# A change to a kernel

A Trainium2 kernel in raw Bass. Each change is traced through the code before it is run; then its result is given, and at the end why.

## The inputs

From the reference program:

~~~python
D_MODEL = 1024
BATCH = 1
SEQ = 512
DEPTH = 2
GRID_W = 64
CTX_LEN = 256
N_MIXERS = 2
BLK = 128
WINDOW = 128
ROPE_BASE = 10000.0
EPS = 1e-6
NEG_INF = -1e30
A_HEADS = 16
A_KV_HEADS = 4
A_GROUP = A_HEADS // A_KV_HEADS
A_HEAD_DIM = 64
A_WIDTH = A_HEADS * A_HEAD_DIM
A_KV_WIDTH = A_KV_HEADS * A_HEAD_DIM
A_IN = A_WIDTH + 2 * A_KV_WIDTH + A_WIDTH
B_HEADS = 16
B_NOPE = 64
B_ROPE = 32
B_V = 64
B_Q_RANK = 256
B_KV_RANK = 128
B_WIDTH = B_HEADS * B_V
B_IN = B_Q_RANK + B_KV_RANK + B_ROPE + B_WIDTH
CHUNK = 64
HEAD_DIM = 64
ROPE_THETA = 10000.0
A_Q_HEADS = (D_MODEL // 2) // HEAD_DIM
A_KV_HEADS_2 = A_Q_HEADS // 4
A_WINDOW = 128
A_PREV_CHUNKS = A_WINDOW // CHUNK
B_KEY_DIM = 128
B_VAL_DIM = 128
B_HEADS_2 = (D_MODEL // 2) // B_VAL_DIM
B_BLOCK = 32
C_HEADS = D_MODEL // HEAD_DIM
C_PREV_CHUNKS = 8
REL_CLIP = 128
D_FF = 2816
CONV_WIDTH = 3
A_Q_DIM = A_Q_HEADS * HEAD_DIM
A_KV_DIM = A_KV_HEADS_2 * HEAD_DIM
B_QK_DIM = B_HEADS_2 * B_KEY_DIM
ODD_IN = 3 * C_DIM
def setup_inputs(seed=0):
    out = dict(first_inputs(seed))
    for name, value in second_inputs(seed + 1).items():
        if name != "x":
            out[name + "_2"] = value
    return out
def setup_inputs(seed=0):
    import zlib
    import numpy as np
    out = dict(_drawn_inputs(seed))
    spreads = {}
    factors = {'norm_g_0': 4.621,
     'a_sinks_0': 8.0,
     'norm_g_1': 7.003,
     'b_q_norm_1': 8.0,
     'b_kv_norm_1': 4.59,
     'even_sinks_2': 8.0,
     'hgrn_norm_w_2': 3.477,
     'ffn_conv_b_2': 3.54}
    for name, (base, spread) in spreads.items():
        noise = np.random.default_rng([zlib.crc32(name.encode()), seed]).standard_normal(out[name].shape)
        drawn = base * np.exp(spread * noise) if base else spread * noise
        out[name] = __import__('jax').numpy.asarray(drawn.astype(out[name].dtype))
    for name, factor in factors.items():
        out[name] = (out[name] * factor).astype(out[name].dtype)
    return out
~~~

## The kernel

This version passes the check below. Parts that the changes do not touch are left out, as marked.

~~~python
from contextlib import ExitStack
import numpy as np
import concourse.bass as bass
from concourse import mybir
F32 = mybir.dt.float32
BF16 = mybir.dt.bfloat16
F32R = mybir.dt.float32r
U8 = mybir.dt.uint8
U32 = mybir.dt.uint32
ALU = mybir.AluOpType
ACT = mybir.ActivationFunctionType
AX_X = mybir.AxisListType.X
P = 128
D = 1024
KC = D // P
S = 512
C = 256
R = S + C
NT = S // P
# ... lines 20 to 24 left out
HD = 64
SLOT = 1024
RAW = 3
SPLIT = 3
# ... lines 29 to 35 left out
VCOL = {}
# ... lines 37 to 41 left out
class Signal:
    def __init__(self, sem, name, values, final):
        self.sem, self.name, self.values, self.final, self.n = sem, name, values, final, 0
    def mark(self, *key):
        self.n += 1
        self.values[(self.name, key)] = self.n
        return self.sem, 1
    def __getitem__(self, key):
# ... lines 50 to 52 left out
        return self.sem, self.values.get((self.name, key), 1)
def build(nc, d, out, band_dram, values, final):
    ctx = ExitStack()
    with ctx:
        def sb(name, shape, dt=F32):
            return ctx.enter_context(nc.sbuf_tensor(name, shape, dt))
        def signal(name):
            return Signal(ctx.enter_context(nc.semaphore(name)), name, values, final)
        ps = ctx.enter_context(nc.psum_tensor("ps", [P, 8, 512], F32))
        base = {"free": 0}
        overlays = []
        def over(name, offset, floats, dt=F32):
            with nc.sbuf_tensor("pad_" + name, [P, max(offset, 1)], F32) if offset else ExitStack():
                with nc.sbuf_tensor(name, [P, floats], dt) as t:
                    overlays.append(offset + floats)
                    return t
        AR = 12288
        SQR = AR + 18688
        HH = over("HH", 0, KC * R, F32R)[:, :].rearrange("p (k r) -> p k r", r=R)
        HL = over("HL", KC * R, KC * R, F32R)[:, :].rearrange("p (k r) -> p k r", r=R)
# ... lines 73 to 82 left out
        SQ = over("SQ", SQR, 2 * R)[:, :].rearrange("p (a b) -> p a b", b=R)
# ... lines 84 to 87 left out
        TMP = over("TMP", SQR, 4 * 512)[:, :].rearrange("p (a b) -> p a b", b=512)
        VR = over("VR", SQR, 4 * P)[:, :].rearrange("p (t c) -> p t c", c=P)
        HM = over("HM", SQR + 512, P)
        MROW = over("MROW", SQR + 3 * 512, 256)
        maskf = over("maskf", SQR + 1024, 512)[:, :]
        def arena_r(name, offset, n, width=S):
            return over(name, AR + offset, n * width, F32R)[:, :].rearrange("p (k r) -> p k r", r=width)
        a_oh, a_ol = arena_r("a_oh", 0, 8, R), arena_r("a_ol", 10752, 8, R)
        e_oh = [arena_r("e_oh0", 0, 4), arena_r("e_oh1", 7680, 4)]
# ... lines 97 to 110 stand in the diff
        f_h, f_l = arena_r("f_h", 0, 10), arena_r("f_l", 5120, 10)
        ctx.enter_context(nc.sbuf_tensor("regions", [P, max(overlays)], F32))
        XC = sb("XC", [P, KC, R])
        raww = sb("raww", [P, RAW, SLOT])
        WH = sb("WH", [P, SPLIT, SLOT], F32R)
        with nc.sbuf_tensor("PT2", [P, 6 * S], F32) as t:
            PT = [PT0, PT1, t[:, :].rearrange("p (b q) -> p b q", q=S)]
        WL = sb("WL", [P, SPLIT, SLOT], F32R)
# ... lines 119 to 159 left out
        landed = [ctx.enter_context(nc.semaphore(f"landed{i}")) for i in range(RAW)]
        vecs_in = ctx.enter_context(nc.semaphore("vecs_in"))
        consts_in = ctx.enter_context(nc.semaphore("consts_in"))
        ada_in = [ctx.enter_context(nc.semaphore(f"ada_in{i}")) for i in range(4)]
        rows_in = ctx.enter_context(nc.semaphore("rows_in"))
        ext_in = ctx.enter_context(nc.semaphore("ext_in"))
        rope_in = [ctx.enter_context(nc.semaphore(f"rope_in{i}")) for i in range(3)]
        band_in = [ctx.enter_context(nc.semaphore(f"band_in{i}")) for i in range(2)]
        grow_in = ctx.enter_context(nc.semaphore("grow_in"))
        heads_in = ctx.enter_context(nc.semaphore("heads_in"))
        stored = ctx.enter_context(nc.semaphore("stored"))
        def chain(eng, step, ins):
            ins.then_inc(*step.mark(step.n))
            eng.wait_ge(step.sem, step.n)
# ... lines 174 to 236 left out
        split_at = {key: n for n, key in enumerate(split_keys)}
# ... lines 238 to 248 left out
        def ahead(act, key, more):
            upto = min(split_at[key] + more, len(split_keys) - 1)
            while split_done[0] <= upto:
                k = split_keys[split_done[0]]
                if split_done[0] >= SPLIT:
                    act.wait_ge(*grouped[values.get(("last use", split_keys[split_done[0] - SPLIT]), ())])
                landed_wait(act, k)
                nc.scalar.activation(parts_of(k)[0], raw_slot(k), ACT.Copy).then_inc(*split_hi.mark(k))
                split_done[0] += 1
# ... lines 258 to 271 left out
        def t_bank(key):
            b = TB[turn["t"] % len(TB)]
            turn["t"] += 1
            values[("bank", key)] = b
# ... lines 276 to 281 stand in the diff
            ks = list(ks)
            for k in ks:
# ... lines 284 to 298 left out
        def summed_stat(pe, st, nt):
            claim(pe, 7, (rms_made, (st,)))
            for src, ready, k in ((ACC, summed[st, 6], 0), (SQ[:, 1, :], squared[st, 7], 1)):
                pe.wait_ge(*ready)
# ... lines 303 to 312 left out
        def norm_act(act, st, nk, src, ready, rows):
            for k in range(nk):
                act.wait_ge(*ready(k))
# ... lines 316 to 366 left out
        def late_parts_act(act, st, ready, w):
            for k in range(8):
                act.wait_ge(*ready(k))
# ... lines 370 to 375 left out
            nc.scalar.activation(TMP[:, 0, :], bank(("ss", st)), ACT.Copy).then_inc(*act_out.mark("ss", st))
        def late_root_act(act, st, first):
# ... lines 378 to 382 left out
            nc.scalar.activation(R2B, bank(("rinv", st, 0)), ACT.Copy).then_inc(*act_out.mark("r2", st))
# ... lines 384 to 417 left out
            tl = A["jobs"][r]["tiles"][i]
            n = 2 * (A["at"](r, i) % 2)
            return ps[:, n:n + 2, :].rearrange("p a b -> p (a b)")[:, tl["off"]:tl["off"] + tl["n"] * P]
        def att_scores(pe, A, r, i):
# ... lines 422 to 426 left out
            if A.get("score_wait"):
# ... lines 428 to 495 left out
            for g, (first, blks, eng) in enumerate(A["jobs"][r]["tiles"][i]["lots"]):
# ... lines 497 to 503 left out
        def att_keep(eng_name, A, r, i):
            for g, (first, blks, eng) in enumerate(A["jobs"][r]["tiles"][i]["lots"]):
# ... lines 506 to 510 left out
                if A["pt_free"](r) > 0:
                    e.wait_ge(*pv_made[A["name"], A["pt_free"](r)])
# ... lines 513 to 517 left out
                else:
                    nc.scalar.activation(dst, src, ACT.Copy).then_inc(*pt_act.mark(*key))
        def att_pv(pe, A, r, q0, q1):
# ... lines 521 to 525 left out
                        for g, (first, blks, eng) in enumerate(A["jobs"][h]["tiles"][i]["lots"]):
                            pe.wait_ge(*(pt_dve if eng == "dve" else pt_act)[A["name"], h, i, g])
            for q in range(q0, q1):
                for h in (r - 1, r):
                    blk, a, z, v = A["jobs"][h]["pv"][q]
                    p0 = HD * (h % 2)
                    at, q0_ = A["pt"](h)
                    ins = nc.tensor.matmul(ps[p0:p0 + HD, 7, a:z], v, PT[at][:, blk, q0_ + a:q0_ + z], start=(q == 0),
                                           stop=(q == n - 1), skip_group_check=True)
            if q1 == n:
                ins.then_inc(*pv_made.mark(A["name"], r))
# ... lines 537 to 552 left out
        def att_dve(dve, A):
            for t in range(A["steps"]):
# ... lines 555 to 562 left out
                if t in A["keep_at"]:
                    q = A["keep_at"][t]
                    dve.wait_ge(*pv_made[A["name"], q])
# ... lines 566 to 570 left out
        def att_act(act, A):
            for t in range(A["steps"]):
# ... lines 573 to 578 left out
                if t in A.get("ahead_at", {}):
                    ahead(act, A["ahead_at"][t], 0)
                if t in A["spread_at"]:
# ... lines 582 to 587 stand in the diff
                    q = A["spread_at"][t]
                    g = A["gate"](A["jobs"][q])
                    pool.wait_ge(*bc_made[A["name"], q])
# ... lines 591 to 596 stand in the diff
            p0, q2 = HD * hh, A["q2"][m % 2]
            if m >= 2:
                n = A["per"] * (m - 1) - 1
                act.wait_ge(*scores_made[A["name"], n, A["jobs"][n]["nq"] - 1])
            nc.scalar.activation(q2[p0:p0 + HD, hh, :], A["q"][p0:p0 + HD, m, :], ACT.Copy)\
                .then_inc(*act_out.mark("q2", A["name"], m, hh))
        def pair_q_low(dve, A, m, hh):
            p0, q2 = HD * hh, A["q2"][m % 2]
            dve.wait_ge(*act_out["q2", A["name"], m, hh])
            nc.vector.tensor_tensor(q2[HD - p0:2 * HD - p0, hh, :], A["q"][p0:p0 + HD, m, :],
# ... lines 607 to 616 stand in the diff
                m, s = (n - 1) // A["per"] + 1, (n - 1) % A["per"] - (A["per"] - 2)
                return (m, s) if s >= 0 and m * A["per"] < len(A["jobs"]) else (None, s)
            def act_step_(act, n, i):
                m, s = step(n)
                if m is not None and i == 0:
                    pair_q_high(act, A, m, s)
                    if s == 0 and m % 2 == 0:
                        pair_k_high(act, A, m // 2)
# ... lines 625 to 630 left out
            def wait(pe, r, i):
                if i == 0:
                    m = r // A["per"]
                    pe.wait_ge(*dve_out["q2", A["name"], m, r % 2])
                    pe.wait_ge(*dve_out["kl", A["name"], m // 2])
            A.update({"prep_act": act_step_, "prep_dve": dve_step_, "score_wait": wait})
            return A
        def first_operands(eng, A, q_part, k_part):
            q_part(eng, A, 0, 0)
            k_part(eng, A, 0)
            q_part(eng, A, 0, 1)
# ... lines 642 to 674 left out
        def rope_sum(dve, key, dsts, n):
# ... lines 676 to 678 left out
            ins.then_inc(*dve_out.mark("roped", *key))
            dve.wait_ge(*dve_out[("roped",) + key])
# ... lines 681 to 685 left out
        a_g = part(10752, 6144).rearrange("p (m r) -> p m r", r=R)
# ... lines 687 to 702 left out
        e_gb = part(13824, 2048).rearrange("p (m r) -> p m r", r=S)
# ... lines 704 to 713 left out
        def h_at(r0, nr):
            return lambda k: (HH[:, k, r0:r0 + nr], HL[:, k, r0:r0 + nr])
        LAT = [("lat", 0, S)]
        BOTH = [("lat", 0, S), ("ctx", S, C)]
        def tile(n, parts, lots, off=0):
            return {"n": n, "parts": parts, "lots": lots, "off": off}
        def a_jobs():
            jobs = []
            for m in range(8):
# ... lines 723 to 729 stand in the diff
                            for i in range(NT):
                                q = a_q2[m % 2][:, hh, i * P:(i + 1) * P]
                                lo, hi = max(i - 1, 0), min(i + 2, NT)
                                nl = hi - lo
                                parts = [(0, C, q, k[:, S:R]) for k in (kh, kl)]
                                parts += [(2 * P, nl * P, q, k[:, lo * P:hi * P]) for k in (kh, kl)]
                                if lo < i:
                                    parts.append((2 * P, P, identb[:, :], maskb[:, 0:P]))
# ... lines 738 to 751 left out
        def two_parts(dve, hi, lo, src, done):
            chain(dve, dve_step, nc.vector.tensor_copy(hi, src))
            nc.vector.tensor_tensor(lo, src, hi.bitcast(F32), ALU.subtract).then_inc(*o_made.mark(*done))
        def a_gate(job):
            m, seg = job["pair"]
            return a_g[:, m, 0:S] if seg == "lat" else a_g[:, m, S:R]
        def a_keep(dve, job, r):
            m, seg = job["pair"]
# ... lines 760 to 770 stand in the diff
                return
            r0, nr = (0, S) if seg == "lat" else (S, C)
            g = a_gate(job)
            pool.wait_ge(*dve_out["a scaled", m, seg])
            nc.gpsimd.tensor_copy(a_oh[:, m, r0:r0 + nr], g).then_inc(*pool_out.mark("a high", m, seg))
            pool.wait_ge(*pool_out["a high", m, seg])
            nc.gpsimd.tensor_tensor(a_ol[:, m, r0:r0 + nr], g, a_oh[:, m, r0:r0 + nr].bitcast(F32), ALU.subtract)\
                .then_inc(*pool_out.mark("a low", m, seg))
            pool.wait_ge(*pool_out["a low", m, seg])
# ... lines 780 to 804 left out
        def a_fill_dve(dve, t):
# ... lines 806 to 808 left out
            if r and r % KC == 0:
# ... lines 810 to 812 left out
                at = VCOL[f"ada_b_{l}"] + 8 * g
# ... lines 814 to 818 left out
            if r < len(fillers):
# ... lines 820 to 825 left out
                else:
                    dve.wait_ge(*dve_out["mrow", r - 1])
# ... lines 828 to 834 stand in the diff
                                      "pv_plan": lambda r: (3, 4) if r % 4 == 1 else (5, 2),
# ... lines 836 to 841 stand in the diff
                p0 = HD * (m % 2)
                tiles = []
# ... lines 844 to 853 left out
        def b_keep(dve, job, r):
            g = b_gate(job)
            dve.wait_ge(*gated["B", r])
            nc.vector.tensor_tensor(g, ps[:, 7, :], g, ALU.mult).then_inc(*o_made.mark("B", job["pair"]))
# ... lines 858 to 871 left out
        def b_prep_act(act, m, i):
            if i == 0:
                act.wait_ge(*grouped["bq", m])
                if m >= 2:
                    act.wait_ge(*dve_out["roped", "bq", m - 2])
                nc.scalar.activation(b_raw[0:96, m % 2, :], bank(("bq", m))[0:96, :], ACT.Copy, scale=96 ** -0.5)\
                    .then_inc(*act_out.mark("raw", "bq", m))
            elif i < 3:
                a, n = ((0, S), (S, C))[i - 1]
                act.wait_ge(*grouped["bk", m, a])
                if m >= 2:
                    act.wait_ge(*scores_made["B", m - 2, 3])
                nc.scalar.activation(b_k[0:HD, m % 2, a:a + n], bank(("bk", m, a))[0:HD, 0:n], ACT.Copy)\
                    .then_inc(*act_out.mark("bk", m, a))
        def b_prep_dve(dve, m, i):
            if i == 1:
                rope_products(dve, ("bq", m), b_raw[0:96, m % 2, :], ROPE[0:96, 0, :], ROPE[0:96, 1, :], S, swap8)
            elif i == 2:
                if m >= 2:
                    dve.wait_ge(*scores_made["B", m - 2, 3])
                rope_sum(dve, ("bq", m), [(b_q[0:96, m % 2, :], 0, 96)], S)
        def b_wait(pe, r, i):
            if i == 0:
                pe.wait_ge(*act_out["bk", r, S])
                pe.wait_ge(*dve_out["roped", "bq", r])
# ... lines 897 to 900 left out
        def e_jobs():
            jobs = []
            for m in range(4):
                for hh in range(2):
                    p0, kv = HD * hh, m // 2
                    v = lambda blk: e_v[:, blk, kv * HD:(kv + 1) * HD]
                    tiles = []
                    for i in range(NT):
# ... lines 909 to 915 stand in the diff
                    for b in range(NT):
                        pv += [(b, b * P, (b + 1) * P, v(b))]
                        if b + 1 < NT:
                            pv += [(b, (b + 1) * P, (b + 2) * P, v(b))]
                    jobs.append({"nq": NT, "tiles": tiles, "pv": pv, "sink": 16 + 2 * m + hh, "p0": p0,
                                 "pair": (m, "lat")})
            return jobs
        def scaled_parts(dve, name, job, r, hi, lo):
            dve.wait_ge(*bc_made[name, r])
            chain(dve, dve_step, nc.vector.tensor_tensor(OT, ps[:, 7, :], BC, ALU.mult))
            two_parts(dve, hi, lo, OT, (name, job["pair"]))
        def e_keep(dve, job, r):
            m = job["pair"][0]
# ... lines 929 to 934 stand in the diff
                p0 = HD * (m % 2)
                tiles = []
                for i in range(NT):
                    w = (i + 1) * P
                    parts = [(0, w, o_q2[m % 2][:, i * P:(i + 1) * P], k[m % 2][:, 0:w]) for k in (o_kh, o_kl)]
                    parts += [(0, w, flip[:, :], b[:, m % 2, 512 - w:512]) for b in (o_bh, o_bl)]
                    tiles.append(tile(i + 1, parts, [(0, list(range(i + 1)), ("dve", "act")[i % 2])]))
# ... lines 942 to 944 left out
        def o_keep(dve, job, r):
            m = job["pair"][0]
            if m:
                dve.wait_ge(*pool_out["o low", m - 1])
# ... lines 949 to 952 left out
            nc.vector.tensor_tensor(OT[:, :], ps[:, 7, :], BC[:, :], ALU.mult).then_inc(*dve_out.mark("o scaled", m))
        def o_parts_pool(pool, m):
            pool.wait_ge(*dve_out["o scaled", m])
            nc.gpsimd.tensor_copy(o_oh[:, m, :], OT[:, :]).then_inc(*pool_out.mark("o high", m))
            pool.wait_ge(*pool_out["o high", m])
            nc.gpsimd.tensor_tensor(o_ol[:, m, :], OT[:, :], o_oh[:, m, :].bitcast(F32), ALU.subtract)\
                .then_inc(*pool_out.mark("o low", m))
            pool.wait_ge(*pool_out["o low", m])
# ... lines 961 to 972 left out
        def o_prep_dve(dve, m, i):
# ... lines 974 to 979 left out
            if 0 < i < 3:
                at = (p0, o0)[i - 1]
# ... lines 982 to 985 left out
        def o_wait(pe, r, i):
            if i == 0:
                pe.wait_ge(*pool_out["band low", r])
# ... lines 989 to 998 left out
        def sync_program(sp):
# ... lines 1000 to 1007 left out
            for n, (key, src, kc, w, _) in enumerate(panels):
                if n < 2:
                    continue
                if n >= RAW:
                    last = panels[n - RAW]
                    if last[4]:
                        sp.wait_ge(*split_lo[last[0],])
                    else:
                        sp.wait_ge(*grouped[values.get(("last use", last[0]), ())])
# ... lines 1017 to 1021 left out
        def gpsimd_program(pool):
            pool.dma_start(ROPE[:, :, :], d["k_rope_a"]).then_inc(rope_in[0], 16)
            ext = ARENA[0:16, 18000:18641]
            pool.dma_start(ext[:, 384:641], d["odd_rel_bias_rev"]).then_inc(ext_in, 16)
# ... lines 1026 to 1032 left out
            pool.wait_ge(ext_in, 16)
            nc.gpsimd.tensor_copy(ext[:, 0:384], ext[:, 384:385].to_broadcast([16, 384]))\
                .then_inc(*pool_out.mark("ext"))
            pool.wait_ge(*pool_out["ext"])
            pool.dma_start(band_dram[:, 0:641], ext).then_inc(ext_in, 16)
            pool.wait_ge(ext_in, 32)
            split_low(pool, ("a_g", 7))
# ... lines 1040 to 1046 stand in the diff
            pool.wait_ge(*x_made["ao", 7, "ctx"])
            pool.dma_start(b_ukv, d["b_w_ukv_1"]).then_inc(heads_in, 16)
            pool.dma_start(b_uq, d["b_w_uq_1"].rearrange("(k p) n -> p k n", p=P)).then_inc(heads_in, 16)
            split_low(pool, ("b_g", 7))
            att_pool(pool, ATT_B)
            pool.wait_ge(*dve_out["roped", "bq", 15])
# ... lines 1053 to 1056 left out
            pool.wait_ge(*o_made["E", (3, "lat")])
# ... lines 1058 to 1064 left out
            pool.wait_ge(ext_in, 32)
# ... lines 1066 to 1068 left out
            for m in range(16):
# ... lines 1070 to 1072 left out
                nc.gpsimd.memset(o_band[64:P, m % 2, 448:512], NEG).then_inc(*pool_out.mark("band", m))
                pool.wait_ge(*pool_out["band", m])
# ... lines 1075 to 1078 left out
                nc.gpsimd.tensor_copy(o_bh[:, m % 2, :], o_band[:, m % 2, :]).then_inc(*pool_out.mark("band high", m))
                pool.wait_ge(*pool_out["band high", m])
                nc.gpsimd.tensor_tensor(o_bl[:, m % 2, :], o_band[:, m % 2, :], o_bh[:, m % 2, :].bitcast(F32),
                                        ALU.subtract).then_inc(*pool_out.mark("band low", m))
                pool.wait_ge(*pool_out["band low", m])
            o_parts_pool(pool, 6)
            pool.wait_ge(*pv_made["O", 13])
# ... lines 1086 to 1098 left out
        def split_low(pool, key):
            while low_done[0] <= split_at[key]:
                k = split_keys[low_done[0]]
                hi, lo = parts_of(k)
                pool.wait_ge(*split_hi[k,])
                landed_wait(pool, k)
                nc.gpsimd.tensor_tensor(lo, raw_slot(k), hi.bitcast(F32), ALU.subtract).then_inc(*split_lo.mark(k))
                low_done[0] += 1
        def band_row(m):
            return bass.AP(band_dram.tensor, band_dram.offset + m * 768 + 1, [[1, P], [1, 512]])
        def tensor_program(pe):
            pe.wait_ge(vecs_in, 16 * values.get("nvec", 1))
# ... lines 1111 to 1142 left out
            pe.wait_ge(consts_in, 16 * values.get("nconst", 1))
# ... lines 1144 to 1169 left out
        def lin(pe, stage, key, m, h_, segs, *reader_of, ready=None, split=True):
# ... lines 1171 to 1176 left out
            for name, r0, nr in segs:
                gk = (stage, m, name)
                b = lin_bank(gk)
# ... lines 1180 to 1186 stand in the diff
                        else:
                            ins = nc.tensor.matmul(ps[:, b, 0:nr], w[:, k, :], h_(r0, nr)(k), start=(k == 0), stop=(k == 7))
                elif split:
                    ins = split_product(ps[:, b, 0:nr], lambda k: (wh[:, k, :], wl[:, k, :]), h_(r0, nr), range(8))
                else:
# ... lines 1192 to 1198 stand in the diff
            for stage, key, m, reader_of in two:
                pe.wait_ge(*split_lo[key,])
                for name, r0, nr in segs:
                    b = lin_bank((stage, m, name))
                    claim(pe, b, reader_of(m, name))
                    outs.append((stage, key, m, name, r0, nr, b))
            for k in range(8):
                pe.wait_ge(*ready(k))
# ... lines 1207 to 1235 left out
        def mixer_a_pe(pe):
            lin_pair(pe, [("ak", ("a_k", m), m,
                           lambda m, s: (act_out, ("raw", "ak", m)) if s == "lat" else (act_out, ("akc", m)))
                          for m in range(2)], h_at, BOTH, lambda k: h_made["n0", k])
            lin_rows(pe, "av", "a_v", 0, 256, range(6), lambda t: (act_out, ("av", t)))
            for m in range(8):
                lin(pe, "aq", ("a_q", m), m, h_at, BOTH,
# ... lines 1243 to 1254 stand in the diff
                     lambda k: h_made["n1", k])
            for m in range(2):
                lin(pe, "cq", ("b_cq", m), m, h_at, LAT, lambda m, s: (act_out, ("cq", m)))
# ... lines 1258 to 1279 left out
            pe.wait_ge(*act_out["kr", "ctx"])
            pe.wait_ge(*act_out["bv", 5, 1])
            pe.wait_ge(*dve_out["bv", 5, 0])
            att_pe(pe, ATT_B)
# ... lines 1284 to 1290 stand in the diff
            for m in range(2, 4):
                lin(pe, "ef", ("e_f", m), m, h_at, LAT, lambda m, s: (dve_out, ("efr", m)))
# ... lines 1293 to 1296 left out
            for m in range(4):
                lin(pe, "eq", ("e_q", m), m, h_at, LAT, lambda m, s: (dve_out, ("raw", "eq", m)))
            lin_rows(pe, "ev", "e_v", 0, P, range(4), lambda t: (act_out, ("ev", t)))
            for m in range(4):
                lin(pe, "eqb", ("e_qb", m), m, h_at, LAT, lambda m, s: (dve_out, ("qd", m)))
            for i in range(2):
# ... lines 1303 to 1311 stand in the diff
                return lambda k: (e_oh[k // 4][:, k % 4, r0:r0 + nr], e_ol[k // 4][:, k % 4, r0:r0 + nr])
            out_lin(pe, "eo", "e_o", mixed, "s01", lambda k: o_made["E", (k, "lat")] if k < 4 else o_made["hg", k - 4])
# ... lines 1314 to 1320 stand in the diff
        g_s = GB[:, 3584:4096].rearrange("p (t n) -> p t n", n=P)
        g_o = GB[:, 4096:4608]
        g_rec = GB[:, 4608:5120]
        def hgrn_pe(pe):
            for n in range(4):
                b = lin_bank(("ket", n))
                claim(pe, b, (act_out, ("ket", n)))
                pe.wait_ge(*dve_out["ke", n])
# ... lines 1329 to 1443 left out
        def scalar_program(act):
# ... lines 1445 to 1450 left out
            for t, vs in enumerate(VEC_TILES):
                at = 0
                for name, k in vs:
                    src = d[name]
                    nvec[0] += 1
                    act.dma_start(VR[at:at + k, t, :], src).then_inc(vecs_in, 16)
# ... lines 1457 to 1491 left out
            nc.scalar.activation(mrow0, bank("ada0"), ACT.Copy).then_inc(*act_out.mark("mrow0"))
# ... lines 1493 to 1495 left out
            for m in range(2):
                copy_out(act, raw[m % 2], ("ak", m, "lat"), ("raw", "ak", m))
                act.wait_ge(*grouped["ak", m, "ctx"])
# ... lines 1499 to 1507 left out
            ahead(act, ("a_v", 0, 1), 3)
            for m in range(8):
                act.wait_ge(*dve_out["roped", "aq", m - 2] if m >= 2 else dve_out["roped", "ak", m])
                copy_out(act, raw[m % 2], ("aq", m, "lat"), ("raw", "aq", m))
                copy_out(act, a_q[:, m, S:R], ("aq", m, "ctx"), ("aqc", m))
                ahead(act, ("a_q", m), 3)
            for m in range(8):
                copy_out(act, a_g[:, m, 0:S], ("ag", m, "lat"), ("ag", m, "lat"), ACT.Silu)
# ... lines 1516 to 1524 stand in the diff
                norm_square(act, "n1", m, XC[:, m, :], R)
                ahead(act, ("a_o", m), 3)
            norm_sqrt(act, "n1", 8, 6)
            high_parts(act, "n1", 0, 1)
            for s, r0, nr in BOTH:
                copy_out(act, b_ckv[:, r0:r0 + nr], ("ckv", 0, s), ("ckv", s))
            ahead(act, ("b_ckv", 0), 3)
# ... lines 1532 to 1534 left out
            act.wait_ge(*grouped["kr", 0, "ctx"])
            for j in range(2):
                ins = nc.scalar.activation(b_k[64:96, j, S:R], bank(("kr", 0, "ctx"))[96:P, 0:C], ACT.Copy)
            ins.then_inc(*act_out.mark("kr", "ctx"))
# ... lines 1539 to 1577 left out
            for m in range(4):
                ahead(act, ("e_qb", m), 2)
            for i in range(2):
                ahead(act, ("e_i", i, 0), 2)
                for t in range(4):
                    copy_out(act, e_i[:, t, i * 256:(i + 1) * 256], (f"ei{i}", t), (f"ei{i}", t),
                             scale=STAT[:, 1, t:t + 1])
                ahead(act, ("e_i", i, 1), 3)
# ... lines 1586 to 1593 stand in the diff
            y_squares(act, "s01", "e_o")
            post_norm_act(act, "s01", "s02", 2)
            ffn_act(act, 0)
            post_norm_act(act, "s03", "s10", 4)
            ahead(act, ("o_k", 0), 4)
            late_root_act(act, "s10", ("o_k", 0))
            for m in range(8):
                ahead(act, ("o_k", m), 3)
# ... lines 1602 to 1624 left out
        def high_parts(act, st, shift=None, l=None):
            for k in range(8):
                act.wait_ge(*dve_out["scaled", st, k])
# ... lines 1628 to 1655 left out
        def ffn_act(act, l):
# ... lines 1657 to 1664 left out
            def high(m):
# ... lines 1666 to 1668 left out
                nc.scalar.activation(f_h[:, m % 10, :], f_e[:, m % 2, :], ACT.Copy).then_inc(*act_out.mark("fh", l, m))
# ... lines 1670 to 1686 left out
        def vector_program(dve):
# ... lines 1688 to 1706 left out
            nc.vector.tensor_tensor(LB[:, 2, :], l1, LB[:, 0, :], ALU.subtract).then_inc(*dve_out.mark("lbd"))
# ... lines 1708 to 1712 left out
            dve.wait_ge(consts_in, 16 * values.get("nconst", 1))
# ... lines 1714 to 1771 left out
            for k in range(9):
                if k < 8:
                    nc.vector.scalar_tensor_tensor(XC[:, k, 0:S], XC[:, k, 0:S], col("final_g", k),
                                                   bank(("rinv", "nf", 0)), ALU.mult, ALU.mult)\
                        .then_inc(*x_made.mark("nf", k))
# ... lines 1777 to 1810 left out
        def residual(dve, st, segs, l):
            for m in range(8):
                for j, (s, r0, nr) in enumerate(segs):
                    dve.wait_ge(*grouped[st, m, s])
                    nc.vector.scalar_tensor_tensor(XC[:, m, r0:r0 + nr], bank((st, m, s))[:, 0:nr],
                                                   MODS[:, l, 16 + m, j:j + 1], XC[:, m, r0:r0 + nr], ALU.mult, ALU.add)\
                        .then_inc(*(x_made.mark(st, m, s) if len(segs) == 2 else x_made.mark(st, m)))
# ... lines 1818 to 1824 left out
        def normed_parts(dve, st, l=None, w=None):
            dve.wait_ge(*rinv_made[st, 0 if l is None else 4])
            segs = LAT if l is None else BOTH
            for k in range(9):
                if k < 8:
# ... lines 1830 to 1835 left out
                    ins.then_inc(*dve_out.mark("scaled", st, k))
                if k >= 1:
                    q = k - 1
                    dve.wait_ge(*act_out["hh", st, q])
                    for j, (s, r0, nr) in enumerate(segs):
                        t, hi, lo = (b[:, i, r0:r0 + nr] for b, i in ((SQ, q % 2), (HH, q), (HL, q)))
# ... lines 1842 to 1851 left out
        def post_norm(dve, st, w, nxt):
            norm_recip(dve, st, 4)
            dve.wait_ge(*rinv_made[st, 0])
            for k in range(10):
# ... lines 1856 to 1859 left out
                if 1 <= k < 9:
                    dve.wait_ge(*dve_out["ynormed", st, k - 1])
                    nc.vector.tensor_tensor(XC[:, k - 1, 0:S], XC[:, k - 1, 0:S], y_of[st][:, k - 1, :], ALU.add)\
                        .then_inc(*x_made.mark(st, k - 1))
# ... lines 1864 to 1874 left out
        def even_dve(dve):
# ... lines 1876 to 1907 left out
            for n in range(4):
# ... lines 1909 to 1911 left out
                chain(dve, dve_step, nc.vector.tensor_tensor(e_qb[:, n, :], e_qb[:, n, :], R2B, ALU.mult))
# ... lines 1913 to 1915 left out
                dve.wait_ge(*act_out["elc", n])
                nc.vector.tensor_tensor(e_kd[:, n, :], e_kd[:, n, :], e_kk[:, n, :], ALU.mult)\
# ... lines 1918 to 1927 stand in the diff
            dve.wait_ge(*o_made["E", (3, "lat")])
            nc.vector.memset(g_s[:, :, :], 0.0).then_inc(*dve_out.mark("gs0"))
# ... lines 1930 to 1980 left out
        def ffn_dve(dve, l):
# ... lines 1982 to 1998 left out
                nc.vector.tensor_tensor(f_e[:, m % 2, :], bank((f"v{l}", m, "lat")), f_e[:, m % 2, :],
                                        ALU.mult).then_inc(*dve_out.mark("prod", l, m))
            def low(m):
                dve.wait_ge(*act_out["fh", l, m])
                nc.vector.tensor_tensor(f_l[:, m % 10, :], f_e[:, m % 2, :], f_h[:, m % 10, :].bitcast(F32),
                                        ALU.subtract).then_inc(*dve_out.mark("fa", l, m))
# ... lines 2005 to 2043 left out
E_ORDER = np.concatenate([np.arange(0, 16), np.arange(32, 48), np.arange(16, 32), np.arange(48, 64)])
def rope_tables():
# ... lines 2046 to 2066 left out
    at = E_ORDER[p % 64] % 32
# ... lines 2068 to 2120 left out
~~~

## The check

Each version is built for the chip and then run in the instruction-level simulator with its race detector on. The run must end, and the outputs must be finite and agree with the reference within bounds. A version can fail by a data race, a semaphore race, a deadlock, NaN or inf, wrong values, a read of memory that it has not written, or a refusal by the build. The simulator fills memory that was never written with NaN and refuses most reads of bytes that still belong to an earlier tile.

## Change 1, to the kernel above

~~~diff
--- before.py
+++ after.py
@@ -97,14 +97,13 @@
         e_ol = [arena_r("e_ol0", 9728, 4), arena_r("e_ol1", 11776, 4)]
         o_oh, o_ol = arena_r("o_oh", 0, 8), arena_r("o_ol", 4096, 8)
         PK = KC * R + 6 * S
-        a_kh = over("a_kh", PK, 4 * R, F32R)[:, :].rearrange("p (j r) -> p j r", r=R)
+        a_kh = [None] + [over(f"a_kh{j}", PK + j * R, R, F32R)[:, :] for j in range(1, 4)]
         a_kl = arena_r("a_kl", 6144, 4, R)
         a_q2 = [arena_r("a_q2_0", 16896, 2, R),
                 over("a_q2_1", SQR, 2 * R, F32R)[:, :].rearrange("p (h r) -> p h r", r=R)]
-        e_kh = over("e_kh", PK, 2 * S, F32R)[:, :].rearrange("p (j r) -> p j r", r=S)
         e_kl = arena_r("e_kl", 2048, 2)
-        e_q2 = [over(f"e_q2_{i}", PK + (2 + 2 * i) * S, 2 * S, F32R)[:, :].rearrange("p (h r) -> p h r", r=S)
-                for i in range(2)]
+        e_q2 = [over(f"e_q2_{i}", o, 2 * S, F32R)[:, :].rearrange("p (h r) -> p h r", r=S)
+                for i, o in enumerate((SQR + 2 * S, PK + 4 * S))]
         o_kh, o_kl, o_q2 = [[over(f"o_{n}0", AR + 15360 + i * S, S, F32R)[:, :], over(f"o_{n}1", PK + i * S, S, F32R)[:, :]]
                             for i, n in enumerate(("kh", "kl", "q2"))]
         o_bh, o_bl = arena_r("o_bh", 13312, 2), arena_r("o_bl", 14336, 2)
@@ -276,6 +275,8 @@
             return b
         def bank(key):
             return ps[:, values.get(("bank", key), 0), :]
+        a_kh[0] = WH[:, split_at["a_g", 5] % SPLIT, 0:R]
+        e_kh = [WH[:, split_at["e_gb", 1] % SPLIT, j * S:(j + 1) * S] for j in range(2)]
         def last_use(key, *product):
             values[("last use", key)] = product
         def split_product(out, lhs, rhs, ks, start=True, stop=True):
@@ -582,6 +583,8 @@
                     att_spread_keep(act, A, A["spread_at"][t])
                 if r is not None and "prep_act" in A and r + 1 < len(A["jobs"]):
                     A["prep_act"](act, r + 1, i)
+                if t in A.get("high_at", {}):
+                    a_high_act(act, A["high_at"][t])
         def att_pool(pool, A):
             for t in range(A["steps"]):
                 if t in A["spread_at"]:
@@ -591,6 +594,8 @@
                     nc.gpsimd.tensor_tensor(g, g, A["bc"][:, 0:g.shape[-1]], ALU.mult)\
                         .then_inc(*gated.mark(A["name"], q))
                     pool.wait_ge(*gated[A["name"], q])
+                if t in A.get("low_at", {}):
+                    split_low(pool, A["low_at"][t])
                 if "parts_pool" in A and t in A["keep_at"]:
                     A["parts_pool"](pool, A["jobs"][A["keep_at"][t]])
         def pair_q_high(act, A, m, hh):
@@ -607,10 +612,10 @@
                                     q2[p0:p0 + HD, hh, :].bitcast(F32), ALU.subtract)\
                 .then_inc(*dve_out.mark("q2", A["name"], m, hh))
         def pair_k_high(act, A, j):
-            nc.scalar.activation(A["kh"][:, j, :], A["k"][:, j, :], ACT.Copy).then_inc(*act_out.mark("kh", A["name"], j))
+            nc.scalar.activation(A["kh"][j], A["k"][:, j, :], ACT.Copy).then_inc(*act_out.mark("kh", A["name"], j))
         def pair_k_low(dve, A, j):
             dve.wait_ge(*act_out["kh", A["name"], j])
-            nc.vector.tensor_tensor(A["kl"][:, j, :], A["k"][:, j, :], A["kh"][:, j, :].bitcast(F32), ALU.subtract)\
+            nc.vector.tensor_tensor(A["kl"][:, j, :], A["k"][:, j, :], A["kh"][j].bitcast(F32), ALU.subtract)\
                 .then_inc(*dve_out.mark("kl", A["name"], j))
         def pair_prep(A):
             def step(n):
@@ -723,7 +728,7 @@
                 for seg in ("lat", "ctx"):
                     for hh in range(2):
                         p0, kv = HD * hh, m // 2
-                        kh, kl = a_kh[:, kv, :], a_kl[:, kv, :]
+                        kh, kl = a_kh[kv], a_kl[:, kv, :]
                         v = lambda blk: a_v[:, blk, kv * HD:(kv + 1) * HD]
                         tiles = []
                         if seg == "lat":
@@ -760,11 +765,17 @@
             r0, nr = (0, S) if seg == "lat" else (S, C)
             g = a_gate(job)
             dve.wait_ge(*gated["A", r])
-            if m < 7:
-                nc.vector.tensor_tensor(g, ps[:, 7, 0:nr], g, ALU.mult).then_inc(*dve_out.mark("a scaled", m, seg))
-                return
-            chain(dve, dve_step, nc.vector.tensor_tensor(g, ps[:, 7, 0:nr], g, ALU.mult))
-            two_parts(dve, a_oh[:, m, r0:r0 + nr], a_ol[:, m, r0:r0 + nr], g, ("A", (m, seg)))
+            nc.vector.tensor_tensor(g, ps[:, 7, 0:nr], g, ALU.mult).then_inc(*dve_out.mark("a scaled", m, seg))
+            if m == 7:
+                dve.wait_ge(*act_out["a high", seg])
+                nc.vector.tensor_tensor(a_ol[:, m, r0:r0 + nr], g, a_oh[:, m, r0:r0 + nr].bitcast(F32), ALU.subtract)\
+                    .then_inc(*o_made.mark("A", (m, seg)))
+        def a_high_act(act, r):
+            m, seg = ATT_A["jobs"][r]["pair"]
+            r0, nr = (0, S) if seg == "lat" else (S, C)
+            act.wait_ge(*dve_out["a scaled", m, seg])
+            nc.scalar.activation(a_oh[:, m, r0:r0 + nr], a_gate(ATT_A["jobs"][r]), ACT.Copy)\
+                .then_inc(*act_out.mark("a high", seg))
         def a_parts_pool(pool, job):
             m, seg = job["pair"]
             if m == 7:
@@ -828,7 +839,7 @@
                     ins = nc.vector.tensor_tensor(MROW[:, :], MROW[:, :], bank(key)[:, 0:256], ALU.add)
                 ins.then_inc(*dve_out.mark("mrow", r))
         ATT_A = pair_prep(finish_att({"name": "A", "jobs": a_jobs(), "scale": HD ** -0.5, "keep_o": a_keep, "parts_pool": a_parts_pool,
-                                      "kept": lambda p: (dve_out, ("a scaled",) + p) if p[0] < 7 else (o_made, ("A", p)),
+                                      "kept": lambda p: (dve_out, ("a scaled",) + p),
                                       "fill_pe": a_fill_pe, "fill_dve": a_fill_dve, "per": 4, "gate": a_gate,
                                       "pt": lambda r: ((0, 0), (2, 0), (1, 0), (1, C))[r % 4],
                                       "pt_free": lambda r: (r - 4) | 1,
@@ -836,6 +847,9 @@
                                       "bc": BCA, "bc_free": lambda r: gated["A", r],
                                       "q": a_q, "k": a_k, "q2": a_q2, "kh": a_kh, "kl": a_kl}))
         ATT_A["ahead_at"] = {t: ("a_o", m) for m, t in enumerate((88, 90, 92))}
+        last = {q: t for t, q in ATT_A["spread_at"].items()}
+        ATT_A["low_at"] = {last[29]: ("a_o", 1), last[31]: ("a_o", 2)}
+        ATT_A["high_at"] = {t: q for t, q in ATT_A["keep_at"].items() if q >= 29 and q % 2}
         def b_jobs():
             jobs = []
             for m in range(16):
@@ -909,7 +923,7 @@
                         q = e_q2[m % 2][:, hh, i * P:(i + 1) * P]
                         lo = max(i - 1, 0)
                         nl = i + 1 - lo
-                        parts = [(0, nl * P, q, k[:, kv, lo * P:(i + 1) * P]) for k in (e_kh, e_kl)]
+                        parts = [(0, nl * P, q, k[:, lo * P:(i + 1) * P]) for k in (e_kh[kv], e_kl[:, kv, :])]
                         parts.append((0, nl * P, identb[:, :], maskb[:, 2 * P + (2 - nl) * P:4 * P]))
                         tiles.append(tile(nl, parts, [(0, list(range(lo, i + 1)), ("dve", "act")[i % 2])]))
                     pv = []
@@ -929,6 +943,7 @@
             scaled_parts(dve, "E", job, r, e_oh[0][:, m, :], e_ol[0][:, m, :])
         ATT_E = pair_prep(finish_att({"name": "E", "jobs": e_jobs(), "scale": HD ** -0.5, "keep_o": e_keep,
                                       "per": 2, "bc": BC, "bc_free": lambda r: o_made["E", (r // 2, "lat")], "q": e_q, "k": e_k, "q2": e_q2, "kh": e_kh, "kl": e_kl}))
+        ATT_E["ahead_at"] = {ATT_E["at"](7, 3) + m: ("e_o", m) for m in range(3)}
         def o_jobs():
             jobs = []
             for m in range(16):
@@ -1040,7 +1055,6 @@
             att_pool(pool, ATT_A)
             pool.wait_ge(*dve_out["roped", "aq", 7])
             pool.dma_start(ROPE[:, :, :], d["k_rope_b"]).then_inc(rope_in[1], 16)
-            pool.wait_ge(*pv_made["A", 29])
             for m in range(8):
                 split_low(pool, split_keys[split_at["a_o", m] + 2])
                 sum_squares(pool, "n1", m, R)
@@ -1180,7 +1194,7 @@
                 claim(pe, b, *[f(m, name) for f in reader_of])
                 if ready:
                     for k in range(8):
-                        pe.wait_ge(*ready(k))
+                        pe.wait_ge(*ready(k, name))
                         if split:
                             ins = split_product(ps[:, b, 0:nr], lambda k: (wh[:, k, :], wl[:, k, :]), h_(r0, nr), [k],
                                                 k == 0, k == 7)
@@ -1192,7 +1206,6 @@
                     for k in range(8):
                         ins = nc.tensor.matmul(ps[:, b, 0:nr], w[:, k, :], h_(r0, nr)(k), start=(k == 0), stop=(k == 7))
                 ins.then_inc(*grouped.mark(*gk))
-                ready = None
             last_use(key, *gk)
         def lin_pair(pe, two, h_, segs, ready, st=None):
             outs = []
@@ -1243,12 +1256,10 @@
                     lambda m, s: (act_out, ("raw", "aq", m)) if s == "lat" else (act_out, ("aqc", m)))
             for m in range(8):
                 lin(pe, "ag", ("a_g", m), m, h_at, BOTH, lambda m, s: (act_out, ("ag", m, s)))
-            pe.wait_ge(*dve_out["roped", "aq", 7])
-            pe.wait_ge(*act_out["ag", 7, "ctx"])
             att_pe(pe, ATT_A)
             for m in range(8):
                 lin(pe, "ao", ("a_o", m), m, lambda r0, nr: lambda k: (a_oh[:, k, r0:r0 + nr], a_ol[:, k, r0:r0 + nr]),
-                    BOTH, lambda m, s: (x_made, ("ao", m, s)), ready=(lambda k: pool_out["a low", k, "ctx"] if k < 7 else o_made["A", (k, "ctx")]) if m == 0 else None)
+                    BOTH, lambda m, s: (x_made, ("ao", m, s)), ready=(lambda k, s: pool_out["a low", k, s] if k < 7 else o_made["A", (k, s)]) if m == 0 else None)
         def mixer_b_pe(pe):
             lin_pair(pe, [("ckv", ("b_ckv", 0), 0, lambda m, s: (act_out, ("ckv", s))),
                           ("kr", ("b_kr", 0), 0, lambda m, s: (act_out, ("kr", s)))], h_at, BOTH,
@@ -1284,7 +1295,7 @@
             for m in range(8):
                 lin(pe, "bo", ("b_o", m), m, lambda r0, nr: lambda k: b_g[:, k, r0:r0 + nr], LAT,
                     lambda m, s: (x_made, ("bo", m)), split=False,
-                    ready=(lambda k: o_made["B", (k, "lat")]) if m == 0 else None)
+                    ready=(lambda k, s: o_made["B", (k, s)]) if m == 0 else None)
         def even_pe(pe):
             lin_pair(pe, [("ef", ("e_f", m), m, lambda m, s: (dve_out, ("efr", m))) for m in range(2)], h_at, LAT,
                      lambda k: h_made["s00", k], "s00")
@@ -1303,9 +1314,7 @@
                 lin_rows(pe, f"ei{i}", "e_i", i, 256, range(4), lambda t: (act_out, (f"ei{i}", t)))
             for m in range(4):
                 lin(pe, "egb", ("e_gb", m), m, h_at, LAT, lambda m, s: (dve_out, ("egbr", m)))
-            pe.wait_ge(*dve_out["roped", "eq", 3])
             pe.wait_ge(*act_out["ev", 3])
-            pe.wait_ge(*act_out["egb", 3])
             att_pe(pe, ATT_E)
             hgrn_pe(pe)
             def mixed(r0, nr):
@@ -1314,7 +1323,7 @@
         def out_lin(pe, stage, name, h_, st, ready):
             for m in range(8):
                 lin(pe, stage, (name, m), m, h_, LAT, lambda m, s: (dve_out, ("y", st, m)),
-                    ready=ready if m == 0 else None)
+                    ready=(lambda k, s: ready(k)) if m == 0 else None)
         g_vb = GB[:, 0:1024].rearrange("p (b n) -> p b n", n=512)
         g_ke = GB[:, 1024:1536].rearrange("p (t n) -> p t n", n=P)
         g_st = GB[:, 1536:3584].rearrange("p (b n) -> p b n", n=P)
@@ -1516,9 +1525,10 @@
                 copy_out(act, a_g[:, m, S:R], ("ag", m, "ctx"), ("ag", m, "ctx"), ACT.Silu)
                 if m < 7:
                     ahead(act, ("a_g", m), min(3, 7 - m))
-            act.wait_ge(*dve_out["roped", "aq", 7])
-            act.wait_ge(ext_in, 32)
-            first_operands(act, ATT_A, pair_q_high, pair_k_high)
+                if m == 6:
+                    act.wait_ge(*dve_out["roped", "aq", 7])
+                    act.wait_ge(ext_in, 32)
+                    first_operands(act, ATT_A, pair_q_high, pair_k_high)
             att_act(act, ATT_A)
             for m in range(8):
                 act.wait_ge(*x_made["ao", m, "ctx"])
@@ -1586,8 +1596,10 @@
             for m in range(4):
                 act.wait_ge(*dve_out["egbr", m])
                 nc.scalar.activation(e_gb[:, m, :], e_gb[:, m, :], ACT.Silu).then_inc(*act_out.mark("egb", m))
-                ahead(act, ("e_gb", m), 3)
-            first_operands(act, ATT_E, pair_q_high, pair_k_high)
+                if m < 3:
+                    ahead(act, ("e_gb", m), 3 - m)
+                if m == 2:
+                    first_operands(act, ATT_E, pair_q_high, pair_k_high)
             att_act(act, ATT_E)
             hgrn_act(act)
             act.wait_ge(*pv_made["E", 7])
@@ -1918,10 +1930,11 @@
                     .then_inc(*dve_out.mark("kd", n))
                 nc.vector.tensor_tensor(e_f[:, n, :], e_f[:, n, :], e_kk[:, n, :], ALU.mult)\
                     .then_inc(*dve_out.mark("ke", n))
+            dve.wait_ge(*dve_out["ke", 3])
             for m in range(4):
                 late_scaled(dve, e_gb[:, m, :], ("egb", m, "lat"), ("egbr", m), "s00")
-            dve.wait_ge(*dve_out["ke", 3])
-            first_operands(dve, ATT_E, pair_q_low, pair_k_low)
+                if m == 2:
+                    first_operands(dve, ATT_E, pair_q_low, pair_k_low)
             att_dve(dve, ATT_E)
             hgrn_dve(dve)
         def hgrn_dve(dve):
~~~

### Trace

1. The hunks in order.
- Allocation: `a_kh[1..3]` stay at PK+j*R. `e_kh` leaves PK. `e_q2_0` moves to SQR+2*S, and `e_q2_1` stays at PK+4*S.
- `a_kh[0]` becomes the WH slot of ("a_g",5), and `e_kh` becomes the WH slot of ("e_gb",1).
- `att_act` gains `high_at`, and `att_pool` gains `low_at`.
- `pair_k_*`, `a_jobs` and `e_jobs` use list indexing.
- `a_keep` with m=7 now takes the high half from ScalarE. `kept` is "a scaled" for every pair.
- `ATT_E` gains `ahead_at`.
- Pool loses the wait on pv_made A 29.
- `lin` calls `ready(k, name)` for every segment.
- PE loses waits before `att_pe` A and E.
- `first_operands` moves before the last gate panel on ScalarE in A and on both ScalarE and VectorE in E.

2. Widths. A WH slot is 1024 floats. `a_kh[0]` takes R=768, and `e_kh` takes 2*512=1024, exactly one slot. `A["kh"][j]` and `kh[:, lo*P:hi*P]` are 2-D views, and `k[:, S:R]` works on both `a_kh[kv]` and `a_kl[:, kv, :]`. The F32R dtype is that of WH. No new allocation grows: SQR+2*S+2*S ends at SQR+2048, which is the end of TMP.

3. Does the first write of `a_kh[0]` meet a live weight? Let a_g 5 be in slot s. Then a_g 6 is in s+1, a_g 7 in s+2 and a_o 0 in s again. ScalarE writes after `copy_out` of ("ag",6,"ctx"), which follows PE's group for ag 6, so the ag 5 matmuls are complete because MATMULs complete in program order. Pool's read of `hi` in slot s is ordered through `split_lo`, which PE waited on. `ahead(act, ("a_g", m), min(3, 7 - m))` never goes past a_g 7. This closes.

4. Does a_o 0 overwrite `a_kh[0]` too early? It is read for kv=0, so m=0,1, jobs 0 to 7. The ahead sits at step 88. ScalarE has passed `pair_q_high` with m=7, which waits `scores_made` of job 23. That is far beyond job 7.

5. Why could `first_operands` not run this early before? PK=6144+3072=9216, inside HL (6144 to 12288), which ag 7 still reads. `a_kh[0]` is now outside it. The index j=1 is written by prep at n=7 (m=2, s=0), after ScalarE consumed ag 7. `a_q2_0` is at AR+16896, above `a_g`, which ends at AR+16896. The ext rows at 18000 are covered by `act.wait_ge(ext_in, 32)`, which is kept. Pool raises ext_in without needing ag 7, so no cycle forms.

6. PE no longer waits for act_out ag 7 ctx. The operands are covered by `pe.wait_ge(*dve_out["q2", ...])` and `kl`. The PSUM question is whether scores in banks 0 to 3 can land on an unread ag 7 bank. The claim lines of `att_scores` are left out. `lin` and `summed_stat` both claim a bank with its next reader, which is consistent with tracking through a claim, but the printed lines do not prove it for attention.

7. `a_keep` with m=7. VectorE marks "a scaled", waits for "a high", then subtracts into `a_ol`. `a_ol` at 10752 is the same memory as `a_g`, so the subtraction is in place, element on element. ScalarE's read of g completes before it because of the wait. `high_at` takes q=29 (7,"lat") and q=31 (7,"ctx"). ScalarE waits for "a scaled" at the same step as VectorE's keep. A cycle would need ScalarE, earlier in that step, to wait on VectorE work placed after the keep. Nothing printed does so. Bank 7 is freed by "a scaled", which marks completion of its read.

8. Pool's `low_at`. PT2 is allocated and released just before WL. Both have 3072 floats, so PT[2] is WL. Job 29 has 29%4=1 and uses PT[2]. Its PV matmuls read WL until pv_made A 29. Pool now writes a_o 0 and a_o 1 lows after `bc_made[A, 29]` and the gate multiply, with no pv_made wait. Is that ordered? VectorE's wait on pv_made is separate from `gated`, so the gate does not prove it. Only PE's order can: if the spread matmul behind bc_made is issued after the last PV of job 29, then bc_made implies it. The construction of `spread_at` and the PE side are left out. This stays open and is the largest risk.

9. The split_hi waits for the same place: a_o 1 is written by ScalarE at step 90 and a_o 2 at 92. Job 29's last tile is at step 91, and its spread can only come after that. Pool's wait has a producer that does not depend on it. The raw slots of a_o 0 to 2 are released by PE's matmuls on the last three filler panels, inside `att_pe`, which do not wait for these lows.

10. `ready(k, name)`. Lat waits "a low" k "lat" and o_made A (7,"lat"), and ctx waits its own keys. Both are marked: Pool marks m<7 for both segments, and `a_keep` marks m=7 for both. B asks o_made B (k,"lat"), equal to `job["pair"]`. `out_lin` wraps its one-argument lambda. Dropping `ready = None` only adds waits that are met.

11. E. The slots run e_gb 1 in t, e_gb 2 in t+1, e_gb 3 in t+2 and e_o 0 in t. ScalarE writes `e_kh[0]` after egbr 2, hence after PE's egb 2 group, hence after e_gb 1. `3 - m` stops at e_gb 3. VectorE waits "ke" 3 before the loop, so `e_kl` writes keep that wait. `e_q2_1` in HL is written by prep inside `att_act`, after egbr 3.

12. `e_q2_0` at SQR+1024 to SQR+2047 overlaps maskf, MROW and TMP. The printed readers of those are earlier stages, and ScalarE's write follows egbr 2 on VectorE. Any even-stage temporary there is in lines left out.

13. E ahead at at(7,3)=31 overwrites the slot while job 7 reads `e_kh[1]`. A wait of the step that implies the scores of (7,3) are made would be in the left-out lines before `ahead_at`, where the exponentials belong. The E lows stay behind Pool's `o_made["E", (3, "lat")]`, so PT[2] is safe there.

14. Weighing. Slot reuse, operand waits, ready keys and the high/low handoff all close. Two orders rest on unseen lines. The riskier new access is Pool's WL write at the spread step of job 29, where the only printed guard is `pool.wait_ge(*bc_made[A["name"], q])`. It is safe if PE issues the spread behind the PV, and a data race otherwise. The care taken over HL, WH and ke 3 tips the forecast slightly toward a pass, with a race as the main alternative.

Verdict before the run: it passes the check (chance of passing: 56 in 100).

### Result

The version failed with a data race.

~~~text
RaceCondition: Single-core race (core 0)
WRITE(WL) without proper synchronization with prior op READ(PT2) which is PE instruction #2233, but this WRITE is only synchronized with PE instructions through #2227.
Prior Instruction I-3163 :  PE Matmult out=[dt.float32@ps_set+265728:[[4096, 64], [1, 512]]] in=[dt.float32@PT2_set+2560:[[3072, 128], [1, 512]], dt.float32@ARENA_set+10688:[[18688, 128], [1, 64]]] start_tensor_calc=False stop_tensor_calc=False tile_size=(128, 64) tile_position=(0, 64) 
Current Instruction I-20127 :  PL TensorTensor wait:S[landed1]>=288 out=[dt.float32r@WL_set+2048:[[3072, 128], [1, 1024]]] in=[dt.float32@raww_set+1024:[[3072, 128], [1, 1024]], dt.float32@WH_set+2048:[[3072, 128], [1, 1024]]] op=AluOpType.subtract  update:S[split_lo]++1
~~~

## Trying a fix

Step 8 left this order open. PE #2233 reads block 5 of PT2 for job 29; Pool's I-20127 writes WL slot 2 in `low_at`, synchronized only through #2227. So `bc_made` precedes the last PV. The dropped `pv_made["A", 29]` wait must return, before `split_low`, keeping the lows early.

~~~diff
--- before.py
+++ after.py
@@ -596,4 +596,5 @@
                     pool.wait_ge(*gated[A["name"], q])
                 if t in A.get("low_at", {}):
+                    pool.wait_ge(*pv_made[A["name"], 29])
                     split_low(pool, A["low_at"][t])
                 if "parts_pool" in A and t in A["keep_at"]:
~~~

The wait covers every matmul of job 29 that reads PT2, and jobs 30 and 31 use PT[1]. Pool has already signalled `gated` for job 29, and its delayed lows feed only the output projection, so a cycle is unlikely. The repeated wait before a_o 2 is already met. The remaining risk is a fault hidden by this race: the bank order entering attention, or the E overlays at SQR and WH, whose guards are partly left out. Chance of passing: 70 in 100.

The patched version passed the check.

The run confirms that the restored wait closes the race and that no deadlock or second fault follows in the simulator; the patched version was not run on a chip. The patch cures the fault and keeps `low_at`. It gives up the overlap of the first early lows with the rest of job 29's PV, and Pool work behind them waits too. The try's "feed only the output projection" was too narrow: the printed `sp.wait_ge(*split_lo[last[0],])` also makes later weight loads wait for these lows. The run shows that this closes no cycle. Moving those lows to job 29's keep step, behind "a scaled", is another possible place, not run.

## Why change 1 failed

The rule that decides the case is that engines which share memory race unless something orders them, as the Trainium skill's architecture overview states. Before the change, `pool.wait_ge(*pv_made["A", 29])` stood after `att_pool` and ahead of the a_o lows. `pv_made` sits on the final PV matmul, and the tensor engine page says MATMULs complete in program order, so one wait covers all of them. A chip could give PV corrupted probabilities; not run.

The trace in hindsight. Step 8 found the exact place and left the order open. Step 14 then leaned to a pass because of "The care taken over HL, WH and ke 3", which orders nothing about WL. Its "Slot reuse" among the things that close and its "Two orders rest on unseen lines" were also wrong: steps 6, 8, 12 and 13 each leave an order to lines not printed, and steps 8 and 13 concern the reuse of slots.

The printed code weighed the other way. `g` is multiplied by `A["bc"]` with no PV result in it, and `a_keep` then does `dve.wait_ge(*gated["A", r])` before it multiplies `ps[:, 7, 0:nr]`. Spread and keep also have separate schedules, `spread_at` and `keep_at`. So the spread is a stage before the keep, and nothing printed makes it imply finished PV matmuls. The deleted wait was the only printed wait of Pool on job 29's PV before those low writes; waits of VectorE on `pv_made` hold Pool only where Pool waits, directly or through a chain of waits, for something that VectorE signals after them, and no such wait is printed for job 29 before the lows.

The waits in step 9 protect the weight's high half and raw data, not PT2's reader. The patched version keeps the places that steps 6, 12 and 13 left open, and it passes.

To carry over. When a change deletes a wait on the last reader of overlaid bytes and moves the overwrite earlier, require an order that covers that reader, directly or through a chain of waits; a signal from another stage of the same job, such as a normaliser broadcast, proves that its PV matmuls are done only where that signal is itself ordered after them.
